# A change to a kernel

A Trainium2 kernel in Tile. Each change is traced through the code before it is run; then its result is given, and at the end why.

## The inputs

From the reference program:

~~~python
D_MODEL = 1024
BATCH = 1
SEQ = 2048
DEPTH = 1
HG_HEADS = 8
HG_DK = 128
HG_DV = D_MODEL // HG_HEADS
HG_CHUNK = 64
RET_HEADS = 8
RET_DV = D_MODEL // RET_HEADS
RET_DK = RET_DV // 2
RET_CHUNK = 128
ROPE_BASE = 10000.0
EPS = 1e-6
HG_Q = HG_HEADS * HG_DK
HG_V = HG_HEADS * HG_DV
RET_Q = RET_HEADS * RET_DK
RET_V = RET_HEADS * RET_DV
SPLITS = [HG_Q, HG_Q, HG_V, HG_V, RET_Q, RET_Q, RET_V, RET_V, D_MODEL, D_MODEL]
D_IN = sum(SPLITS)
kernel_name = "hybrid_hgrn2_retention_gated_block"
_drawn_inputs = setup_inputs
def setup_inputs(seed: int = 0) -> dict:
    key = jax.random.key(seed)
    ks = jax.random.split(key, 12)
    f32 = jnp.float32
    x = jax.random.normal(ks[0], (BATCH, SEQ, D_MODEL), f32)
    c = jax.random.normal(ks[1], (BATCH, D_MODEL), f32)
    norm_g = 1.0 + 0.05 * jax.random.normal(ks[2], (DEPTH, D_MODEL), f32)
    w_ada = 0.5 * D_MODEL ** -0.5 * jax.random.normal(ks[3], (DEPTH, D_MODEL, 3 * D_MODEL), f32)
    b_ada = 0.02 * jax.random.normal(ks[4], (DEPTH, 3 * D_MODEL), f32)
    w_in = D_MODEL ** -0.5 * jax.random.normal(ks[5], (DEPTH, D_MODEL, D_IN), f32)
    hg_lb_logits = 0.5 * jax.random.normal(ks[6], (DEPTH + 1, HG_Q), f32)
    hg_norm_g = 1.0 + 0.05 * jax.random.normal(ks[7], (DEPTH, HG_V), f32)
    ret_norm_g = 1.0 + 0.05 * jax.random.normal(ks[8], (DEPTH, RET_V), f32)
    w_out = D_MODEL ** -0.5 * jax.random.normal(ks[9], (DEPTH, D_MODEL, D_MODEL), f32)
    final_g = 1.0 + 0.05 * jax.random.normal(ks[10], (D_MODEL,), f32)
    return {"x": x, "c": c, "norm_g": norm_g, "w_ada": w_ada, "b_ada": b_ada,
            "w_in": w_in, "hg_lb_logits": hg_lb_logits, "hg_norm_g": hg_norm_g,
            "ret_norm_g": ret_norm_g, "w_out": w_out, "final_g": final_g}
def setup_inputs(seed=0):
    import zlib
    import numpy as np
    out = dict(_drawn_inputs(seed))
    spreads = {}
    factors = {'norm_g': 4.096, 'b_ada': 3.833, 'hg_lb_logits': 8.0, 'hg_norm_g': 8.0, 'ret_norm_g': 8.0}
    for name, (base, spread) in spreads.items():
        noise = np.random.default_rng([zlib.crc32(name.encode()), seed]).standard_normal(out[name].shape)
        drawn = base * np.exp(spread * noise) if base else spread * noise
        out[name] = __import__('jax').numpy.asarray(drawn.astype(out[name].dtype))
    for name, factor in factors.items():
        out[name] = (out[name] * factor).astype(out[name].dtype)
    return out
~~~

## The kernel

This version passes the check below. Parts that the changes do not touch are left out, as marked.

~~~python
from contextlib import ExitStack, contextmanager
from itertools import chain
import concourse.bass as bass
import concourse.tile as tile
from concourse import mybir
from concourse.masks import make_identity
from concourse._compat import with_exitstack
F32 = mybir.dt.float32
F32R = mybir.dt.float32r
I32 = mybir.dt.int32
U8 = mybir.dt.uint8
AF = mybir.ActivationFunctionType
ALU = mybir.AluOpType
AX = mybir.AxisListType
PSUM = bass.MemoryType.PSUM
DRAM = bass.MemoryType.DRAM
EPS = 1e-6
D = 1024
L = 2048
P = 128
KT = D // P
H = 8
NP = H // 2
SB = 1024
NSB = L // SB
BLK = 512
NBLK = SB // BLK
CH = SB // P
NA = 28
# ... lines 30 to 57 stand in the diff
    nc = tc.nc
    V, S, G = nc.vector, nc.scalar, nc.gpsimd
    class InOrder:
        def matmul(self, **kw):
            return tc.keep_in_program_order(nc.tensor.matmul(**kw))
        def transpose(self, **kw):
            return tc.keep_in_program_order(nc.tensor.transpose(**kw))
    PE = InOrder()
    cpool = ctx.enter_context(tc.tile_pool(name="cpool", bufs=1))
    apool = ctx.enter_context(tc.tile_pool(name="apool", bufs=1))
    wpool = ctx.enter_context(tc.tile_pool(name="wpool", bufs=1))
    upool = ctx.enter_context(tc.tile_pool(name="upool", bufs=1))
    dpool = ctx.enter_context(tc.tile_pool(name="dpool", bufs=1, space=DRAM))
    pp = ctx.enter_context(tc.tile_pool(name="pp", bufs=1, space=PSUM))
    small = {"o": 2, "lv": 1, "x0": 1, "x1": 1, "v": 1}
    def bank(name, tag):
        return pp.tile([P, 512], F32, name=name, tag=tag, bufs=small[tag])
    def tmp(name, cols=512):
        return upool.tile([P, cols], F32, name=name, tag="tp", bufs=NTP)
    def dram(name, shape):
        return dpool.tile(shape, F32, name=name, tag=name)
    def const(name, shape, src, dt=F32):
# ... lines 80 to 83 left out
    def const_(name, shape, src, dt=F32):
# ... lines 85 to 87 left out
    NC = 4 * NBLK
# ... lines 89 to 96 left out
        G.tensor_copy(out=dmsk, in_=m32[:, 64:66].unsqueeze(1).broadcast_to([P, NC, 2]))
        for t, src in lates:
            nc.sync.dma_start(out=t, in_=src)
        V.tensor_scalar(out=epsx, in0=epsx, scalar1=float(P), scalar2=None, op0=ALU.mult)
        V.tensor_scalar(out=gnt, in0=gnt, scalar1=float(P) ** 0.5, scalar2=None, op0=ALU.mult)
    ident = cpool.tile([P, P], F32, name="ident", tag="ident")
# ... lines 103 to 108 left out
    xrows = []
    xwhere = [("f", 1)] + [("k", 2)] * 2 + [("q", 2)] * 2 + [("A", NA)] * 3
    for t in range(8):
        tag, bufs = xwhere[t]
        n = {"f": 2 * 513, "k": 1025, "q": 1024, "A": 1024}[tag]
        pool = apool if tag == "A" else upool
        xrows.append(pool.tile([P, n], F32, name=f"xrow{t}", tag=tag, bufs=bufs)[:, 0:1024])
# ... lines 116 to 118 left out
        load_rows(t)
    ng = const("ng", [P, KT], a["ng_t"])
    bad = const("bad", [P, 2 * KT], a["bada_t"])
# ... lines 122 to 127 stand in the diff
    V.tensor_scalar(out=bad[:, KT : 2 * KT], in0=bad[:, KT : 2 * KT], scalar1=1.0, scalar2=None, op0=ALU.add)
    def lower_bounds():
        lbt = tmp("lbt", 4 * H)
        V.tensor_tensor(out=lbt[:, 0:H], in0=lg[:, 0:H], in1=lg[:, H : 2 * H], op=ALU.max)
        V.tensor_tensor(out=lbt[:, H : 2 * H], in0=lg[:, 0:H], in1=lbt[:, 0:H], op=ALU.subtract)
        V.tensor_tensor(out=lbt[:, 2 * H : 3 * H], in0=lg[:, H : 2 * H], in1=lbt[:, 0:H], op=ALU.subtract)
        S.activation(out=lbt[:, H : 3 * H], in_=lbt[:, H : 3 * H], func=AF.Exp)
        V.tensor_tensor(out=lbt[:, 3 * H : 4 * H], in0=lbt[:, H : 2 * H], in1=lbt[:, 2 * H : 3 * H], op=ALU.add)
# ... lines 136 to 141 stand in the diff
            G.tensor_scalar(out=ss, in0=ss, scalar1=n * EPS, scalar2=None, op0=ALU.add)
        else:
            G.tensor_tensor(out=ss, in0=ss, in1=eps, op=ALU.add)
        G.tensor_tensor(out=dst, in0=ss, in1=mhalf.broadcast_to([P, w]), op=ALU.pow)
    epsx = const_("epsx", [P, H], a["epsx"])
# ... lines 147 to 156 stand in the diff
            self.lanes = []
            self.side = []
            self.late = []
# ... lines 160 to 180 left out
        def post(self, wait, fn):
            self.posts.append((self.now + wait, fn))
        def deliver(self, all_=False):
            some = False
            for x in list(self.posts):
                if all_ or x[0] <= self.now:
                    self.posts.remove(x)
                    x[1]()
                    some = True
            return some
# ... lines 191 to 221 left out
    bg = Background()
    held = {}
    def take(tag, cap):
        n = 0
        while held.get(tag, 0) >= cap:
            bg.force()
            n += 1
            if n > 400:
                raise RuntimeError(f"no {tag} is freed")
        if n:
            print("forced", tag, n)
        held[tag] = held.get(tag, 0) + 1
    def give(tag, n=1):
        held[tag] -= n
    combos = {}
    CNAMES = ("A11", "A12", "A22", "S1", "S3", "S2", "S4")
    def halves(t):
        return t[:, 0, :], t[:, 1, :]
    def a_tile(name):
        return halves(apool.tile([P, 2, 512], F32R, name=name, tag="A", bufs=NA))
    def split_into(t, src):
# ... lines 243 to 251 stand in the diff
        use("S3", h21)
        V.tensor_tensor(out=h11, in0=h22, in1=h11, op=ALU.subtract)
        use("S2", h11)
        V.tensor_tensor(out=h12, in0=h12, in1=h11, op=ALU.add)
        use("S4", h12)
    def resident(sb, j):
        def use(nm, src):
# ... lines 259 to 264 stand in the diff
        made = []
        for i in range(2):
            w = apool.tile([P, 1024], F32, name=f"wa{kt}_{i}", tag="A", bufs=NA)
# ... lines 268 to 270 left out
    def row_of_c():
        scb = apool.tile([P, 1024], F32, name="scb", tag="A", bufs=NA)
# ... lines 273 to 284 left out
    def ada(kt, ws, scb):
        m = mods[:, 2 * kt : 2 * kt + 2]
        for i in range(2):
            w = ws[i]
            V.tensor_tensor_reduce(
                out=w, in0=w, in1=scb, scale=1.0, scalar=bad[:, i * KT + kt : i * KT + kt + 1], op0=ALU.mult, op1=ALU.add,
                accum_out=m[:, i : i + 1],
            )
        V.scalar_tensor_tensor(
            out=m[:, 1:2], in0=m[:, 1:2], scalar=float(D) ** 0.5, in1=ng[:, kt : kt + 1], op0=ALU.mult, op1=ALU.mult
        )
        modp[kt], amul[kt] = m[:, 0:1], m[:, 1:2]
    def wsrc(q, b):
        kind, n = QUADS[q][1:]
        k, side = 2 * (b // 2), b % 2
        src, col = {
            "a": (lambda: a["w_a"][n // 2], 2 * (n % 2) + side),
            "v": (lambda: a["w_c"][n // 2], n % 2 + 2 * side),
            "b": (lambda: a["w_b"][n], side),
            "A": (lambda: a["w_d"][n], 2 * side),
            "B": (lambda: a["w_d"][n], 1 + 2 * side),
        }[kind]
# ... lines 307 to 313 stand in the diff
            self.parts = {}
# ... lines 315 to 330 stand in the diff
                nc.scalar.dma_start(out=as_src(t), in_=wsrc(q, {11: 0, 12: 2}.get(b, b)))
                self.nload += 1
        def have(self, q, b):
            while (q, b) not in self.raw:
                if not self.free:
                    raise RuntimeError(f"no weight tile for {QUADS[q]} {b}")
                self.load(0)
            return self.raw[q, b]
        def drop(self, q, b):
            del self.raw[q, b]
            self.free += 1
        def add(self, out, x, y):
            V.tensor_tensor(out=out, in0=x, in1=y, op=ALU.add)
        def split(self, t):
# ... lines 345 to 360 stand in the diff
                    y = [z.rearrange("p (k two h d) -> p two k h d", k=4, h=2, two=2) for z in t]
                    for two in range(2):
                        split_into([z[:, two] for z in y], x[:, two])
# ... lines 364 to 378 stand in the diff
        def pump(self, upto):
            while self.nsplit < min(upto, len(seq)):
                m, q = seq[self.nsplit]
                self.split(halves(wpool.tile([P, 2, 512], F32R, name=f"b{m}_{q}", tag="bw", bufs=NBW)))
    PRIO = 400
    W = Weights()
    ACOMBO = {1: "A11", 2: "A12", 3: "S4", 4: "A22", 5: "S1", 6: "S2", 7: "S3"}
    xb, yb, vb = {}, {}, {}
    def product_step(ps, m, q, j, first, last):
        sb = QUADS[q][0]
        at = combos[sb, ACOMBO[m], j]
        bt = W.parts[m, q]
        at_j = j % 2 * 2 + j // 2
        ls = [z[:, at_j * P : (at_j + 1) * P] for z in bt]
        for n, (x, y) in enumerate(((0, 0), (0, 1), (1, 0))):
            PE.matmul(
                out=ps, lhsT=ls[x], rhs=at[y], start=first and n == 0, stop=last and n == 2,
                skip_group_check=True,
            )
# ... lines 398 to 400 left out
        t = upool.tile([P, 512], F32, name=nm, tag="cc", bufs=NCC)
        S.activation(out=t, in_=ps, func=AF.Copy)
# ... lines 403 to 429 left out
    def xtag(q):
        return f"x{q % 2}"
# ... lines 432 to 449 left out
    hdone, rdone, vsent, rsent, usent, gsent, hfin = {}, {}, {}, {}, {}, {}, {}
    us = {}
    vd = {(h, sb): dram(f"vd{h}_{sb}", [SB, P]) for h in range(H) for sb in range(NSB)}
# ... lines 453 to 464 stand in the diff
            take_a(sb, n, ch, tb, z)
        elif kind == "v":
            take_v(sb, n, ch, tb, z)
        elif kind == "b":
            take_b(sb, n, ch, tb, z)
        else:
            take_g(sb, n, "AB".index(kind), ch, tb, z)
    def take_a(sb, h, ch, tb, z):
# ... lines 473 to 480 left out
            fkq[h, sb] = (f, k, q)
        f, k, q = fkq[h, sb]
# ... lines 483 to 493 stand in the diff
        if (ch, tb) == (0, 1):
            bg.lanes.append(tree(h, sb, f, k, q))
            bg.lanes.append(hgrn_out(h, sb))
    def take_v(sb, h, s, tb, z):
        y = tmp(f"vt{s}_{h}_{sb}_{tb}")
        V.transpose(out=y, in_=z)
        dst = (vdr[h // 2, sb][h % 2] if s else vd[h, sb])[tb * BLK : (tb + 1) * BLK, :]
        def store():
            for i in range(4):
                nc.sync.dma_start(
                    out=dst[:, 32 * i : 32 * i + 32].rearrange("(b a) j -> a b j", a=32),
# ... lines 505 to 511 stand in the diff
    def tables():
        for i, nm in enumerate(("cos", "sin")):
            x, y = tmp(f"tab{i}"), tmp(f"tabt{i}")
# ... lines 515 to 526 left out
    def load_rot(q, tb):
        b = QUADS[q][0] * NBLK + tb
        ct, sn = tmp(f"ct{q}_{tb}"), tmp(f"sn{q}_{tb}")
        sl = slice(b * BLK, (b + 1) * BLK)
        nc.sync.dma_start(out=ct, in_=lin[0, :, sl].unsqueeze(0).broadcast_to([4, 32, BLK]))
        for two in range(2):
            nc.sync.dma_start(
                out=sn[64 * two : 64 * two + 64, :], in_=lin[1 + two, :, sl].unsqueeze(0).broadcast_to([2, 32, BLK])
            )
        rots[tb] = ct, sn
    def take_b(sb, p, s, tb, z):
        b = sb * NBLK + tb
        nm = f"{s}_{p}_{b}"
        ct, sn = rots[tb]
        sw = tmp(f"sw{nm}")
        r = tmp(f"ro{nm}") if (s, tb) == (0, 1) else z
        V.tensor_tensor(out=sw[64:128, :], in0=z[0:64, :], in1=sn[0:64, :], op=ALU.mult)
# ... lines 544 to 566 stand in the diff
        n = 0
        while usent.get((s, h, b), bg.now) > bg.now - 5.0:
            bg.force()
            n += 1
            if n > 400:
# ... lines 572 to 582 stand in the diff
        nm = f"{s}_{h}_{b}"
        if ch == 0:
            sg = tmp(f"sz{nm}")
# ... lines 586 to 593 left out
        else:
            S.activation(out=z, in_=z, func=AF.Sigmoid)
            if tb == 1:
                gpart[1] = z
# ... lines 598 to 606 stand in the diff
        else:
            m = half.pop((h, b))
            V.tensor_tensor(out=m, in0=m, in1=u, op=ALU.add)
# ... lines 610 to 616 stand in the diff
        NU = NBLK
        f0 = upool.tile([P, NU], F32, name=f"f0{nm}", tag="f0", bufs=2)
        V.tensor_copy(out=f0, in_=f[:, :, 0])
        kk = k[:, 0 : NU * 512]
# ... lines 621 to 623 left out
        V.tensor_tensor(out=qk0, in0=q16[:, :, 0], in1=k16[:, :, 0], op=ALU.mult)
# ... lines 625 to 629 left out
        for li in range(7):
# ... lines 631 to 698 left out
            if m == 8:
                for r0 in range(0, P, 32):
# ... lines 701 to 731 stand in the diff
        for i in range(n):
            S.activation(out=junk, in_=pos[i], func=AF.Square, accum_out=ss[:, i : i + 1])
# ... lines 734 to 746 stand in the diff
            nc.sync.dma_start(out=st, in_=std[h])
# ... lines 748 to 776 stand in the diff
                while True:
                    ahead(n)
# ... lines 779 to 782 left out
                po = bank(f"poh{h}_{gc}", "o")
                sl = slice(n * P, (n + 1) * P)
# ... lines 785 to 790 left out
                if gc == 0:
                    V.tensor_copy(out=st, in_=po[:, P : 2 * P])
                elif not last:
# ... lines 794 to 802 stand in the diff
                        hfin[h, sb] = True
                        hnext[0] = (h + 1) % H
# ... lines 805 to 809 left out
    hnext = [0]
    rnext = [(0, 0)]
    def retention(p, sb):
        h0 = 2 * p
        g0 = sb * CH
        while rnext[0] != (sb, p):
            yield True
        rs = upool.tile([P, P], F32, name=f"rs{p}_{sb}", tag="rs", bufs=1)
        if sb:
            nc.sync.dma_start(out=rs, in_=rstd_d[p])
        qks, kzs, vrs, scms, age, u = {}, {}, {}, {}, {}, {}
        rows = [slice(64 * j, 64 * j + 64) for j in range(2)]
        dT = upool.tile([P, 256], F32, name=f"dT{p}_{sb}", tag="dT", bufs=1)
        nc.sync.dma_start(out=dT, in_=a["dT"][:, h0 * P : (h0 + 2) * P])
        def fetch(n):
            g = g0 + n
            qks[n] = upool.tile([P, 2, P], F32, name=f"rqk{p}_{g}", tag="rqk", bufs=NQP)
            sl = slice(n * P, (n + 1) * P)
            nc.sync.dma_start(out=qks[n], in_=rd[p, sb][:, :, sl].rearrange("s p t -> p s t"))
# ... lines 829 to 838 stand in the diff
            while nf < CH and nf <= n + 1:
                b = sb * NBLK + nf // 4
# ... lines 841 to 843 left out
                fetch(nf)
                nf += 1
# ... lines 846 to 856 stand in the diff
            last = g == L // P - 1
# ... lines 858 to 863 stand in the diff
                vb_ = [vrs[m][:, j, :] for j in range(2)]
                po = bank(f"por{p}_{g}", "o")
                pos = [po[:, 0:P], pt[:, 1, P : 2 * P]]
# ... lines 867 to 871 left out
                if not last:
                    for j, r in enumerate(rows):
                        PE.matmul(out=x[r, :], lhsT=kzs[m][:, r], rhs=vb_[j], start=True, stop=True)
# ... lines 875 to 880 stand in the diff
                        out=rs, in0=rs, scalar=gC[:, p : p + 1], in1=x, op0=ALU.mult, op1=ALU.add
                    )
# ... lines 883 to 885 left out
                for j in range(2):
                    PE.matmul(
# ... lines 888 to 900 stand in the diff
                        nc.sync.dma_start(out=rstd_d[p], in_=rs)
            n += 1
# ... lines 903 to 905 left out
        for tb in range(NBLK):
            b = sb * NBLK + tb
            rb = upool.tile([P, 512], F32, name=f"rb{b}", tag="mu", bufs=4)
            for t in range(4):
                ss = upool.tile([P, 2], F32, name=f"xss{b}_{t}", tag="ss", bufs=4)
# ... lines 911 to 950 left out
    def change_h(sb):
        for nm in ("A12", "S1", "A11", "S4", "S2", "S3", "A22"):
            for j in range(4):
# ... lines 954 to 956 left out
                split_into(t, x)
                yield
# ... lines 959 to 973 stand in the diff
        def turned(tb, kt):
            ps = bank(f"xps{tb}_{kt}", ("lv", "v")[tb])
            for n in range(4):
# ... lines 977 to 1031 stand in the diff
        for kt in range(KT):
            w = tmp(f"wg{j}_{kt}")
            nc.sync.dma_start(out=w, in_=a["w_gate"][j, kt])
# ... lines 1035 to 1042 left out
        for _ in range(2):
            yield
        ps = bank(f"gps{j}", "lv")
        PE.matmul(out=ps, lhsT=ones, rhs=acc, start=True, stop=True)
        V.tensor_tensor(out=acc, in0=ps, in1=bgt, op=ALU.add)
        nc.sync.dma_start(out=gated[j], in_=acc)
    def load_wo():
        for nh in range(2):
            gate[nh] = upool.tile([P, 512], F32, name=f"gate{nh}", tag="mu", bufs=4)
            nc.sync.dma_start(out=gate[nh], in_=gated[nh])
            for kt in range(KT):
                w = tmp(f"wr{kt}_{nh}")
                nc.sync.dma_start(out=w, in_=a["w_o"][kt // 2, nh][:, kt % 2, :])
                t = wod[kt, nh] = a_tile(f"wo{kt}_{nh}")
                V.tensor_tensor(out=w, in0=w, in1=gate[nh], op=ALU.mult)
# ... lines 1058 to 1070 left out
    def out_half(t, nh):
        if nh == 0:
            xts[t] = apool.tile([P, 1024], F32, name=f"xo{t}", tag="A", bufs=NA)
            nc.sync.dma_start(out=xts[t], in_=a["x"][t * P : (t + 1) * P, :])
            sss[t] = upool.tile([P, 2], F32, name=f"oss{t}", tag="ss", bufs=4)
        xh = [xts[t][:, i * 512 : (i + 1) * 512] for i in range(2)]
        ss = sss[t]
        fg = pro["fg"]
        ps = bank(f"ops{t}_{nh}", ("x0", "x1", "v")[pro["n"] % 3])
        pro["n"] += 1
        for kt in range(KT):
# ... lines 1082 to 1088 left out
        V.tensor_tensor(out=xh[nh], in0=xh[nh], in1=ps, op=ALU.add)
# ... lines 1090 to 1099 left out
        V.tensor_tensor(out=r[:, 0:1], in0=ss[:, 1:2], in1=ss[:, 0:1], op=ALU.add)
        rstd_of(r[:, 0:1], r[:, 0:1], D)
        S.activation(out=xh[0], in_=xh[0], func=AF.Copy, scale=r[:, 0:1])
        V.scalar_tensor_tensor(
            out=xh[1], in0=xh[1], scalar=r[:, 0:1], in1=fg[:, 512:1024], op0=ALU.mult, op1=ALU.mult
        )
# ... lines 1106 to 1122 stand in the diff
        if QUADS[q] == (1, "a", 5) and m == 1:
            bg.side.append(chain(ada_row(0), ada_row(1)))
        if (m, q) == (1, mid):
            pro["h"] = change_h(1)
        if (m, q - mid) in NEXT:
            some(pro["h"], NEXT[m, q - mid])
        if q == NQ - 1:
# ... lines 1130 to 1133 left out
            if m == 4:
                pro["fg"] = apool.tile([P, 1024], F32, name="fg", tag="A", bufs=NA)
                nc.sync.dma_start(out=pro["fg"], in_=a["fg"].broadcast_to([P, 1024]))
                V.tensor_scalar(
                    out=pro["fg"], in0=pro["fg"], scalar1=float(D) ** 0.5, scalar2=None, op0=ALU.mult
# ... lines 1139 to 1148 stand in the diff
    nm = 1
    for t, nh in order:
        while nm < min(t + 3, L // P):
            if nm == CH:
                bg.drain()
# ... lines 1154 to 1156 left out
    bg.drain()
# ... lines 1158 to 1169 left out
    dT = np.where(rel >= 0, 0.125 / xi[:, :, None], 0.0)
    dT = dT.transpose(1, 0, 2).reshape(P, H * P)
    epsx = (EPS / xi**2).T
    zeta = (np.exp(lg[:, None] * (P - 1.0 - idx)) * 0.125).T
# ... lines 1174 to 1240 left out
~~~

## The check

Each version is built for the chip and then run in the instruction-level simulator with its race detector on. The run must end, and the outputs must be finite and agree with the reference within bounds. A version can fail by a data race, a semaphore race, a deadlock, NaN or inf, wrong values, a read of memory that it has not written, or a refusal by the build. The simulator fills memory that was never written with NaN and refuses most reads of bytes that still belong to an earlier tile. Tile gives a tile its slot at its first write; tiles of one tag take their slots in the order in which the code first writes them, while other ready work may be reordered; a deadlock over slots is found when the kernel is built. The race detector takes semaphore waits and drains, with what follows from them, as order. Queue order serves between TensorE's matmuls and transposes, except in the row-tile case below; on another engine it does not order a compute instruction's write after an earlier compute instruction's read, whatever the distance. It also counts as data races, when nothing orders them, two engines on one PSUM bank and 32-partition quadrant, reads included; two matmuls from different row tiles of one tiling mode into one bank and quadrant; and two Pool instructions in which different Q7 cores both read or both write the same 16 partitions, the cores being counted from each operand's start partition. A wait on an engine's compute instruction covers its earlier compute instructions. Most reads of SBUF or PSUM bytes last written under another tensor's name are refused, padding included.

## Change 1, to the kernel above

~~~diff
--- before.py
+++ after.py
@@ -30,28 +30,21 @@
 NBW = 3
 NR = 5
 NCC = 5
-NTP = 5
+NTP = 4
 NQP = 3
-NVH = 3
-GAP = 7.0
-FIRST = 3
+NVH = 2
+GAP = 8.0
+FIRST = 2
 ORDER = """a0 v0 b0 v1 a1 b1 v2 a2 A0 B0 v3 a3 A1 B1 v4 b2 a4 A2 B2 v5 a5 A3 B3 v6 b3 a6 A4 B4 v7 a7 A5 B5 B6 A6 B7 A7"""
 def all_quads():
     return [(sb, x[0], int(x[1])) for sb in range(NSB) for x in ORDER.split()]
 QUADS = all_quads()
 NQ = len(QUADS)
 def product_order():
-    made = [(5, 0), (3, 0)]
-    for i in range(NQ):
-        nxt = i + 1
-        if i + 1 < FIRST:
-            made += [(6, i), (5, nxt), (7, i), (3, nxt), (4, i)]
-        elif i < FIRST:
-            made += [(6, i), (2, nxt), (7, i), (5, nxt), (4, i)]
-        elif i + 1 < NQ:
-            made += [(1, i), (3, i), (6, i), (2, nxt), (7, i), (5, nxt), (4, i)]
-        else:
-            made += [(1, i), (3, i), (6, i), (7, i), (4, i)]
+    made = [(5, 1), (3, 1), (6, 1)]
+    for i in range(1, NQ):
+        n = i + 1
+        made += [(2, n), (7, i), (1, n), (5, n), (4, i), (3, n), (6, n)] if n < NQ else [(7, i), (4, i)]
     return made
 @with_exitstack
 def tile_hybrid(ctx: ExitStack, tc: tile.TileContext, a: dict, out: bass.AP):
@@ -122,6 +115,7 @@
     lg = const("lg", [P, 2 * H], a["lb_t"])
     lb = cpool.tile([P, H], F32, name="lb", tag="lb")
     omlb = cpool.tile([P, H], F32, name="omlb", tag="omlb")
+    nomlb = cpool.tile([P, H], F32, name="nomlb", tag="nomlb")
     sc = cpool.tile([P, KT], F32, name="sc", tag="sc")
     S.activation(out=sc, in_=cT, func=AF.Sigmoid)
     V.tensor_tensor(out=sc, in0=sc, in1=cT, op=ALU.mult)
@@ -136,6 +130,7 @@
         V.reciprocal(lbt[:, 3 * H : 4 * H], lbt[:, 3 * H : 4 * H])
         V.tensor_tensor(out=lb, in0=lbt[:, H : 2 * H], in1=lbt[:, 3 * H : 4 * H], op=ALU.mult)
         V.tensor_scalar(out=omlb, in0=lb, scalar1=-1.0, scalar2=1.0, op0=ALU.mult, op1=ALU.add)
+        V.tensor_scalar(out=nomlb, in0=lb, scalar1=1.0, scalar2=-1.0, op0=ALU.mult, op1=ALU.add)
     def rstd_of(dst, ss, n, eps=None):
         w = ss.shape[-1]
         if eps is None:
@@ -147,10 +142,9 @@
     gC = const_("gC", [P, NP], a["gC"])
     zeta = const_("zeta", [P, H], a["zeta"])
     gnt = const_("gnt", [P, 2 * H], a["gn"].rearrange("s n (j e) -> e (s n j)", j=2))
-    af = cpool.tile([P, NC, P], F32, name="af", tag="af")
-    G.memset(af, 0.0)
     ad = cpool.tile([P, NC, 32], F32, name="ad", tag="ad")
     G.memset(ad, 0.0)
+    junk = cpool.tile([P, P], F32, name="junk", tag="junk")
     mT_dram = [dram(f"mT{sb}_{b}", [H, P, BLK]) for sb in range(NSB) for b in range(NBLK)]
     class Background:
         def __init__(self):
@@ -243,9 +237,8 @@
         S.activation(out=t[0], in_=src, func=AF.Copy)
         return V.tensor_tensor(out=t[1], in0=src, in1=t[0], op=ALU.subtract)
     def combine(h11, h12, h21, h22, use):
-        use("A11", h11)
-        use("A12", h12)
-        use("A22", h22)
+        for nm, t in (("A11", h11), ("A12", h12), ("A22", h22)):
+            use(nm, t)
         V.tensor_tensor(out=h22, in0=h21, in1=h22, op=ALU.subtract)
         use("S1", h22)
         V.tensor_tensor(out=h21, in0=h11, in1=h21, op=ALU.subtract)
@@ -259,6 +252,9 @@
             t = combos[sb, nm, j] = a_tile(f"{nm}_{sb}_{j}")
             split_into(t, src)
         return use
+    def sums_of(sb, j):
+        use = resident(sb, j)
+        return lambda nm, src: use(nm, src) if nm[0] == "S" else None
     modp, amul = {}, {}
     mods = cpool.tile([P, 2 * KT], F32, name="mods", tag="mods")
     def ada_load(kt):
@@ -307,7 +303,7 @@
         return src()[k : k + 2, :, :, col * P : (col + 1) * P].rearrange("k p i c -> p i k c")
     def as_src(t):
         return t.rearrange("p (i k c) -> p i k c", k=2, i=2)
-    seq = [(m, q) for q in range(FIRST) for m in (1, 2)] + product_order()
+    seq = [(1, 1), (2, 1)] + product_order()
     class Weights:
         def __init__(self):
             self.raw = {}
@@ -315,16 +311,16 @@
             self.nload = 0
             self.nsplit = 0
             self.free = NR
-            self.order = [(q, m + 10) for q in range(FIRST) for m in (1, 2)]
+            self.order = [(1, 11), (1, 12)]
             for m, q in seq:
-                want = {2: (2,), 5: (0, 1), 3: (3,)}.get(m, ())
+                want = {2: (2,), 1: (0,), 5: (1,), 3: (3,)}.get(m, ())
                 if q < FIRST:
                     want = {5: (0, 1), 3: (3,), 6: (2,)}.get(m, ())
                 self.order += [(q, b) for b in want]
         def tile(self, nm):
             self.free -= 1
             return wpool.tile([P, 512], F32, name=nm, tag="r", bufs=NR)
-        def load(self, reserve=1):
+        def load(self, reserve=0):
             while self.nload < len(self.order) and self.free > reserve:
                 q, b = self.order[self.nload]
                 t = self.raw[q, b] = self.tile(f"w{q}_{b}")
@@ -345,16 +341,12 @@
             m, q = seq[self.nsplit]
             have = self.have
             with tc.high_priority(offset=PRIO):
+                first = q < FIRST
                 if m == 5:
-                    b11, b12 = have(q, 0), have(q, 1)
-                    if not self.free:
-                        raise RuntimeError("no tile for a sum of weights")
-                    z = self.raw[q, 5] = self.tile(f"wz{q}")
-                    self.add(z, b11, b12)
+                    self.add(have(q, 0), have(q, 0), have(q, 1))
                 elif m == 6:
-                    self.add(have(q, 5), have(q, 5), have(q, 3))
-                first = q < FIRST
-                b = {1: 11 if first else 0, 2: 12 if first else 2, 3: 3, 4: 2, 5: 5, 6: 5, 7: 1}[m]
+                    self.add(have(q, 0), have(q, 0), have(q, 3))
+                b = {1: 11 if first else 0, 2: 12 if first else 2, 3: 3, 4: 2, 5: 0, 6: 0, 7: 1}[m]
                 src = have(q, b)
                 if QUADS[q][1] == "b":
                     x = src.rearrange("p (k h two d) -> p two k h d", k=4, h=2, two=2)
@@ -364,15 +356,13 @@
                 else:
                     split_into(t, src)
                 if m == 6:
-                    self.add(have(q, 2), have(q, 2), have(q, 5))
+                    self.add(have(q, 2), have(q, 2), have(q, 0))
                     self.add(have(q, 1), have(q, 1), have(q, 3))
             if m == 6:
-                self.drop(q, 5)
+                self.drop(q, 0)
                 self.drop(q, 3)
-            if m in (1, 7, 4) or first and m == 2:
+            if m in (7, 4) or first and m < 3:
                 self.drop(q, b)
-            if m == 5 and first:
-                self.drop(q, 0)
             self.parts[m, q] = t
             self.nsplit += 1
             self.load()
@@ -453,12 +443,13 @@
     vdr = {(p, sb): dram(f"vdr{p}_{sb}", [2, SB, P]) for p in range(NP) for sb in range(NSB)}
     ud = {(s, h, b): dram(f"ud{s}_{h}_{b}", [P, 512]) for s in range(2) for h in range(H) for b in range(2 * NSB)}
     rd = {(p, sb): dram(f"rd{p}_{sb}", [2, P, SB]) for p in range(NP) for sb in range(NSB)}
-    kzd = {(p, sb): dram(f"kzd{p}_{sb}", [SB, P]) for p in range(NP) for sb in range(NSB)}
     std = [dram(f"std{h}", [P, P]) for h in range(H)]
     rstd_d = [dram(f"rsd{p}", [P, P]) for p in range(NP)]
     gated = dram("gated", [2, P, 512])
     fkq = {}
+    seq_q = [0]
     def deliver(q, ch, tb, z):
+        seq_q[0] = q
         sb, kind, n = QUADS[q]
         b = sb * NBLK + tb
         if kind == "a":
@@ -483,11 +474,12 @@
         sg = tmp(f"sg{h}_{sb}_{ch}_{tb}")
         S.activation(out=sg, in_=z, func=AF.Sigmoid)
         if ch == 0:
-            V.tensor_scalar(
-                out=f[:, tb, 0:512], in0=sg, scalar1=omlb[:, h : h + 1], scalar2=lb[:, h : h + 1], op0=ALU.mult, op1=ALU.add
+            S.activation(
+                out=f[:, tb, 0:512], in_=sg, func=AF.Identity, scale=omlb[:, h : h + 1], bias=lb[:, h : h + 1]
             )
-            V.tensor_scalar(
-                out=k[:, tb * 512 : (tb + 1) * 512], in0=f[:, tb, 0:512], scalar1=-1.0, scalar2=1.0, op0=ALU.mult, op1=ALU.add
+            S.activation(
+                out=k[:, tb * 512 : (tb + 1) * 512], in_=sg, func=AF.Identity, scale=nomlb[:, h : h + 1],
+                bias=omlb[:, h : h + 1],
             )
         else:
             V.tensor_tensor(out=q[:, tb * 512 : (tb + 1) * 512], in0=z, in1=sg, op=ALU.mult)
@@ -505,7 +497,7 @@
                     in_=y[32 * i : 32 * i + 32, :].rearrange("a (b j) -> a b j", j=32),
                 )
             vsent[s, h, sb * NBLK + tb] = bg.now
-        bg.post(3.0, store)
+        bg.post(5.0, store)
         if (s, tb) == (0, 1) and h % 2:
             bg.lanes.insert(0, retention(h // 2, sb))
     lin = dram("lin", [3, 32, L])
@@ -544,23 +536,13 @@
         V.tensor_tensor(out=sw[0:64, :], in0=z[64:128, :], in1=sn[64:128, :], op=ALU.mult)
         V.tensor_tensor(out=r, in0=z, in1=ct, op=ALU.mult)
         V.tensor_tensor(out=r, in0=r, in1=sw, op=ALU.add)
-        if s == 1:
-            V.transpose(out=sw, in_=r)
         def store():
             dst = rd[p, sb][s].rearrange("(h two d) t -> two h d t", two=2, d=32)[:, :, :, tb * BLK : (tb + 1) * BLK]
             for two in range(2):
                 nc.sync.dma_start(out=dst[two], in_=r[64 * two : 64 * two + 64, :])
-            if s == 1:
-                kz = kzd[p, sb][tb * BLK : (tb + 1) * BLK, :]
-                for i in range(4):
-                    c0 = (i % 2) * 64 + (i // 2) * 32
-                    nc.sync.dma_start(
-                        out=kz[:, c0 : c0 + 32].rearrange("(b a) j -> a b j", a=32),
-                        in_=sw[32 * i : 32 * i + 32, :].rearrange("a (b j) -> a b j", j=32),
-                    )
             rsent[s, p, b] = bg.now
-        bg.post(4.0, store)
-    gpart, mus, half = {}, {}, {}
+        bg.post(6.0, store)
+    gpart, mus, uts, half, waits = {}, {}, {}, {}, {}
     def fetch_u(q, tb):
         sb, kind, h = QUADS[q]
         s, b = "AB".index(kind), sb * NBLK + tb
@@ -572,11 +554,13 @@
                 raise RuntimeError(f"no u {s} {h} {b}")
         if n:
             print("forced u", s, h, b, n)
-        ut = mus[s, tb] = upool.tile([P, 512], F32, name=f"mu{s}_{h}_{b}", tag="mu", bufs=4)
-        for i in range(4):
-            nc.sync.dma_start(
-                out=ut[32 * i : 32 * i + 32, :].rearrange("e (c j t) -> e c j t", c=4, j=4),
-                in_=ud[s, h, b].rearrange("(j e) (c i t) -> i e c j t", j=4, c=4, i=4)[i],
+        ut = mus[h, s, tb] = upool.tile([P, 512], F32, name=f"mu{s}_{h}_{b}", tag="mu", bufs=4)
+        nc.sync.dma_start(out=ut, in_=ud[s, h, b])
+    def turned_u(h, s, tb, tag):
+        ps = uts[h, s, tb] = bank(f"uT{h}_{s}_{tb}", tag)
+        for c in range(4):
+            PE.transpose(
+                out=ps[:, c * P : (c + 1) * P], in_=mus[h, s, tb][:, c * P : (c + 1) * P], identity=ident
             )
     def take_g(sb, h, s, ch, tb, z):
         b = sb * NBLK + tb
@@ -598,9 +582,15 @@
                 return
             g = gpart.pop(0)
             V.tensor_tensor(out=g, in0=g, in1=z, op=ALU.mult)
-        u = mus.pop((s, tb))
+        if tb == 0:
+            meet(sb, h, s, tb, g)
+        else:
+            waits[0] = (xtag(seq_q[0]), h, s, tb, lambda: meet(sb, h, s, tb, g))
+    def meet(sb, h, s, tb, g):
+        b = sb * NBLK + tb
+        u = mus.pop((h, s, tb))
         V.scalar_tensor_tensor(
-            out=u, in0=g, scalar=gnt[:, s * H + h : s * H + h + 1], in1=u, op0=ALU.mult, op1=ALU.mult
+            out=u, in0=g, scalar=gnt[:, s * H + h : s * H + h + 1], in1=uts.pop((h, s, tb)), op0=ALU.mult, op1=ALU.mult
         )
         if (h, b) not in half:
             half[h, b] = u
@@ -610,7 +600,7 @@
             def store():
                 nc.sync.dma_start(out=mT_dram[b][h], in_=m)
                 msent[h, b] = bg.now
-            bg.post(3.0, store)
+            bg.post(8.0, store)
     msent = {}
     def tree(h, sb, f, k, q):
         nm = f"{h}_{sb}"
@@ -701,31 +691,17 @@
                     S.activation(out=af[r0 : r0 + 32, :, r0 : r0 + 32], in_=ad[r0 : r0 + 32], func=AF.Copy)
         tl = upool.tile([P, NC], F32, name=f"tl{nm}", tag="tl", bufs=2)
         V.tensor_copy(out=tl.rearrange("p (j c) -> p j c", j=NU), in_=f[:, :, 0:4])
-        ff = f.rearrange("p j t -> p (j t)")[:, 0 : NU * 512]
-        placed = kk.rearrange("p (c d) -> p c d", c=NC)
-        age = {}
+        give("f")
+        yield
         for bb in range(NBLK):
-            V.transpose(out=ff[:, bb * 512 : (bb + 1) * 512], in_=kk[:, bb * 512 : (bb + 1) * 512])
-            dk = dpool.tile([P, 512], F32, name=f"dk{nm}_{bb}", tag="dk", bufs=2 * NBLK)
-            def fetch(bb=bb, dk=dk):
-                for j in range(4):
-                    nc.sync.dma_start(
-                        out=placed[32 * j : 32 * j + 32, 4 * bb : 4 * bb + 4, :].rearrange("r c (i t) -> r c i t", i=4),
-                        in_=dk.rearrange("(i r) (c j t) -> j r c i t", i=4, c=4, j=4)[j],
-                    )
-                age[bb] = bg.now
-            def store(bb=bb, dk=dk, fetch=fetch):
-                nc.sync.dma_start(out=dk, in_=ff[:, bb * 512 : (bb + 1) * 512])
-                if bb == NBLK - 1:
-                    give("f")
-                bg.post(4.0, fetch)
-            bg.post(4.0 + 2.0 * bb, store)
-        for bb in range(NBLK):
-            while bb not in age or bg.now < age[bb] + 9.0:
-                yield True
-            us[h, sb * NBLK + bb] = (q, kk, tl, f0)
-            yield True
-    def normed(pos, dsts, nm, junk, eps=None):
+            yield
+            ps = bank(f"kT{nm}_{bb}", "lv")
+            ks = kk[:, bb * 512 : (bb + 1) * 512]
+            for c in range(4):
+                PE.transpose(out=ps[:, c * P : (c + 1) * P], in_=ks[:, c * P : (c + 1) * P], identity=ident)
+            S.activation(out=ks, in_=ps, func=AF.Copy)
+            us[h, sb * NBLK + bb] = (q, kk, tl, f0, bg.now)
+    def normed(pos, dsts, nm, eps=None):
         n = len(pos)
         ss = upool.tile([P, 2], F32, name=f"ss{nm}", tag="ss", bufs=4)
         rr = upool.tile([P, 2], F32, name=f"rr{nm}", tag="rr", bufs=4)
@@ -734,13 +710,12 @@
         rstd_of(rr[:, 0:n], ss[:, 0:n], P, eps)
         for i in range(n):
             S.activation(out=dsts[i], in_=pos[i], func=AF.Copy, scale=rr[:, i : i + 1])
-    def turn_u(s, h, b, u):
-        y = tmp(f"ut{s}_{h}_{b}")
-        V.transpose(out=y, in_=u.rearrange("p c e -> p (c e)"))
+    def send_u(s, h, b, c, u):
         def store():
-            nc.sync.dma_start(out=ud[s, h, b], in_=y)
-            usent[s, h, b] = bg.now
-        bg.post(3.0, store)
+            nc.sync.dma_start(out=ud[s, h, b][:, (c - 1) * P : (c + 1) * P], in_=u.rearrange("p c e -> p (c e)"))
+            if c == 3:
+                usent[s, h, b] = bg.now
+        bg.post(5.0, store)
     def hgrn_out(h, sb):
         st = upool.tile([P, P], F32, name=f"st{h}_{sb}", tag="st", bufs=2)
         if sb:
@@ -748,29 +723,34 @@
         vs, age = {}, {}
         def fetch(n):
             b = sb * NBLK + n // 4
-            vs[n] = upool.tile([P, P], F32, name=f"vh{h}_{sb}_{n}", tag="vh", bufs=NVH)
-            nc.sync.dma_start(out=vs[n], in_=vd[h, sb][n * P : (n + 1) * P, :])
-            age[n] = bg.now
+            t = upool.tile([P, 2, P], F32, name=f"vh{h}_{sb}_{n}", tag="vh", bufs=NVH)
+            nc.sync.dma_start(out=t, in_=vd[h, sb][n * P : (n + 2) * P, :].rearrange("(c t) e -> t c e", t=P))
+            for c in range(2):
+                vs[n + c] = t[:, c, :]
+                age[n + c] = bg.now
         nf = 0
         def ahead(n):
             nonlocal nf
-            while nf < CH and nf <= n + 1:
+            while nf < CH and nf <= n + 2:
                 t = vsent.get((0, h, sb * NBLK + nf // 4))
-                if t is None or t > bg.now - 5.0:
+                if t is None or t > bg.now - 6.0:
                     return
                 fetch(nf)
-                nf += 1
+                nf += 2
         for bb in range(NBLK):
             b = sb * NBLK + bb
-            while (h, b) not in us:
+            while (h, b) not in us or (bb == 0 and h != hnext[0]):
                 if bb == 0 and h == hnext[0]:
                     ahead(0)
                 yield True
-            q, ktok, tl, f0 = us[h, b]
+            q, ktok, tl, f0, made = us[h, b]
+            while bg.now < made + 5.0:
+                yield True
             if b:
                 V.tensor_scalar(out=st, in0=st, scalar1=f0[:, bb : bb + 1], scalar2=None, op0=ALU.mult)
-            u = upool.tile([P, 4, P], F32, name=f"uh{h}_{b}", tag="uh", bufs=1)
             for cc in range(4):
+                if cc % 2 == 0:
+                    u = upool.tile([P, 2, P], F32, name=f"uh{h}_{b}_{cc}", tag="uh", bufs=2)
                 n = 4 * bb + cc
                 gc = 4 * b + cc
                 last = gc == L // P - 1
@@ -794,9 +774,10 @@
                     V.scalar_tensor_tensor(
                         out=st, in0=st, scalar=tl[:, n : n + 1], in1=po[:, P : 2 * P], op0=ALU.mult, op1=ALU.add
                     )
-                normed([o], [u[:, cc, :]], f"h{h}_{gc}", po[:, 2 * P : 3 * P])
+                normed([o], [u[:, cc % 2, :]], f"h{h}_{gc}")
+                if cc % 2:
+                    send_u(0, h, b, cc, u)
                 if cc == 3:
-                    turn_u(0, h, b, u)
                     if bb == NBLK - 1:
                         give("q")
                         give("k")
@@ -829,10 +810,8 @@
             age[n] = bg.now
         def fetch_v(n):
             g = g0 + n
-            kzs[n] = upool.tile([P, P], F32, name=f"rkz{p}_{g}", tag="rkz", bufs=2)
             vrs[n] = upool.tile([P, 2, P], F32, name=f"vr{p}_{g}", tag="vr", bufs=2)
             sl = slice(n * P, (n + 1) * P)
-            nc.sync.dma_start(out=kzs[n], in_=kzd[p, sb][sl, :])
             nc.sync.dma_start(out=vrs[n], in_=vdr[p, sb][:, sl, :].rearrange("j t e -> t j e"))
         n = nf = 0
         while n <= CH:
@@ -846,11 +825,6 @@
             if n < CH and (n not in age or bg.now < age[n] + 6.0):
                 yield True
                 continue
-            if n:
-                for j, r in enumerate(rows):
-                    S.activation(
-                        out=kzs[n - 1][:, r], in_=kzs[n - 1][:, r], func=AF.Copy, scale=zeta[:, h0 + j : h0 + j + 1]
-                    )
             if n < CH:
                 fetch_v(n)
             m, g = n - 1, g0 + n - 1
@@ -858,6 +832,8 @@
             pt = pp.tile([P, 2, 512], F32, name=f"rt{p}_{g0 + n}", tag="rt", bufs=1)
             x = pt[:, 0, P : 2 * P]
             if n < CH:
+                kz = pt[:, 1, 2 * P : 3 * P]
+                PE.transpose(out=kz, in_=qks[n][:, 1, :], identity=ident)
                 for j, r in enumerate(rows):
                     PE.matmul(out=pt[:, j, 0:P], lhsT=qks[n][r, 1, :], rhs=qks[n][r, 0, :], start=True, stop=True)
             if n:
@@ -875,6 +851,9 @@
             if n < CH:
                 scms[n] = upool.tile([P, 2, P], F32, name=f"scm{p}_{g0 + n}", tag="scm", bufs=2)
                 V.tensor_tensor(out=scms[n], in0=pt[:, :, 0:P], in1=dT.rearrange("p (j t) -> p j t", j=2), op=ALU.mult)
+                kzs[n] = upool.tile([P, P], F32, name=f"rkz{p}_{g0 + n}", tag="rkz", bufs=2)
+                for j, r in enumerate(rows):
+                    S.activation(out=kzs[n][:, r], in_=kz[:, r], func=AF.Copy, scale=zeta[:, h0 + j : h0 + j + 1])
             if n:
                 if g and not last:
                     V.scalar_tensor_tensor(
@@ -888,13 +867,13 @@
                         out=pos[j], lhsT=scms[m][:, j], rhs=vb_[j], start=g == 0, stop=True, skip_group_check=True
                     )
                 b = g // 4
-                if m % 4 == 0:
+                if m % 2 == 0:
                     for j in range(2):
-                        u[j] = upool.tile([P, 4, P], F32, name=f"ur{h0 + j}_{b}", tag="ur", bufs=2)
-                normed(pos, [u[j][:, m % 4, :] for j in range(2)], f"r{p}_{g}", po[:, 2 * P : 3 * P], epsx[:, h0 : h0 + 2])
-                if m % 4 == 3:
+                        u[j] = upool.tile([P, 2, P], F32, name=f"ur{h0 + j}_{g}", tag="ur", bufs=4)
+                normed(pos, [u[j][:, m % 2, :] for j in range(2)], f"r{p}_{g}", epsx[:, h0 : h0 + 2])
+                if m % 2:
                     for j in range(2):
-                        turn_u(1, h0 + j, b, u[j])
+                        send_u(1, h0 + j, b, m % 4, u[j])
                 if m == CH - 1:
                     rnext[0] = (sb, p + 1) if p + 1 < NP else (sb + 1, 0)
                     if not last:
@@ -959,15 +938,14 @@
     def opening():
         was = {0: ada_load(0)}
         scb = row_of_c()
-        W.load()
         was[4] = ada_load(4)
         for t in range(4, 8):
             load_rows(t)
-        rs = {}
+        sqj = upool.tile([P, 1024], mybir.dt.bfloat16, name="sqj", tag="tp", bufs=NTP)
+        raws = {}
         def stats(t):
             ss = upool.tile([P, 2], F32, name=f"x0ss{t}", tag="ss", bufs=4)
-            sq = pp.tile([P, 2, 512], F32, name=f"x0sq{t}", tag="rt", bufs=1)
-            S.activation(out=sq.rearrange("p a b -> p (a b)"), in_=xrows[t], func=AF.Square, accum_out=ss[:, 0:1])
+            S.activation(out=sqj, in_=xrows[t], func=AF.Square, accum_out=ss[:, 0:1])
             r = upool.tile([P, 2], F32, name=f"x0r{t}", tag="rr", bufs=4)
             rstd_of(r[:, 0:1], ss[:, 0:1], D)
             S.activation(out=xrows[t], in_=xrows[t], func=AF.Copy, scale=r[:, 0:1])
@@ -977,55 +955,105 @@
                 PE.transpose(
                     out=ps[:, n * P : (n + 1) * P], in_=xrows[4 * tb + n][:, kt * P : (kt + 1) * P], identity=ident
                 )
-            x = tmp(f"h0_{tb}_{kt}")
+            if tb:
+                x = tmp(f"h0_{tb}_{kt}")
+            elif kt == 3:
+                x = upool.tile([P, 512], F32, name="h0_3", tag="cc", bufs=NCC)
+            elif kt == 7:
+                x = tmp("h0_7")
+            else:
+                if kt < 4:
+                    raws[kt] = apool.tile([P, 2, 512], F32, name=f"h0_{kt}", tag="A", bufs=NA)
+                x = raws[kt % 4][:, kt // 4, :]
             S.activation(out=x, in_=ps, func=AF.Identity, scale=amul[kt], bias=modp[kt])
             return x
+        def split_a(tb, kt, x):
+            if kt < 4 and tb:
+                t = [upool.tile([P, 512], F32R, name=f"A21_{kt}_{i}", tag="mu", bufs=4) for i in range(2)]
+                split_into(t, x)
+                return t
+            nm = "A22" if tb else ("A11", "A12")[kt // 4]
+            t = combos[0, nm, kt % 4] = a_tile(f"{nm}_0_{kt % 4}")
+            split_into(t, x)
+            return t
+        hs, ats = {}, {}
+        KO = [0, 4, 1, 5, 2, 6, 3, 7]
+        def prepare(tb, s):
+            kt = KO[s]
+            if tb == 0:
+                ada(kt, was.pop(kt), scb)
+            hs[tb, kt] = turned(tb, kt)
+            ats[tb, kt] = split_a(tb, kt, hs[tb, kt])
+        def plain_step(ps, b, at, kt):
+            j = kt % 4
+            at_j = j % 2 * 2 + j // 2
+            ls = [z[:, at_j * P : (at_j + 1) * P] for z in plain[b]]
+            for n, (x, y) in enumerate(((0, 0), (0, 1), (1, 0))):
+                PE.matmul(
+                    out=ps, lhsT=ls[x], rhs=at[y], start=kt == KO[0] and n == 0, stop=kt == KO[-1] and n == 2,
+                    skip_group_check=True,
+                )
+        def part_tile(nm, tag, bufs):
+            return [upool.tile([P, 512], F32R, name=f"{nm}_{x}", tag=tag, bufs=bufs) for x in range(2)]
         for t in range(4):
             stats(t)
-        hs = {}
-        KO = [0, 4, 1, 5, 2, 6, 3, 7]
-        for i in range(2 * FIRST):
-            m, q = seq[i]
-            if i < NBW:
-                t = halves(wpool.tile([P, 2, 512], F32R, name=f"b{m}_{q}", tag="bw", bufs=NBW))
+        plain = {}
+        def plain_split(b):
+            w = W.tile(f"wp{b}")
+            nc.scalar.dma_start(out=as_src(w), in_=wsrc(0, b))
+            if b < 3:
+                t = halves(wpool.tile([P, 2, 512], F32R, name=f"bp{b}", tag="bw", bufs=NBW))
             else:
-                tag, bufs = ("cc", NCC) if i < NBW + 2 else ("ur", 2)
-                t = [upool.tile([P, 512], F32R, name=f"b{m}_{q}_{x}", tag=tag, bufs=bufs) for x in range(2)]
-            W.split(t)
-        for s, kt in enumerate(KO):
+                t = part_tile("bp3", "cc", NCC)
+            split_into(t, w)
+            W.free += 1
+            plain[b] = t
+        for b in (0, 1):
+            plain_split(b)
+        prepare(0, 0)
+        for b in (2, 3):
+            plain_split(b)
+        W.load()
+        W.split(part_tile("b1_1", "cc", NCC))
+        W.split(halves(upool.tile([P, 2, 512], F32R, name="b2_1", tag="af", bufs=1)))
+        two = pp.tile([P, 2, 512], F32, name="c01_y1", tag="rt", bufs=1)
+        acc = {(0, 0): bank("c00", "o"), (1, 0): bank("c10", "o"), (1, 1): bank("c11", "x0"), (0, 1): two[:, 0, :]}
+        xb[1], yb[1] = bank("x1", "x1"), two[:, 1, :]
+        for s in range(KT + 2):
+            if s < 2:
+                for t in (4 + 2 * s, 5 + 2 * s):
+                    stats(t)
             if s + 2 < KT:
                 was[KO[s + 2]] = ada_load(KO[s + 2])
-            ada(kt, was.pop(kt), scb)
-            hs[0, kt] = turned(0, kt)
-            if s == 1:
-                for t in range(4, 8):
-                    stats(t)
-                hs[1, 0] = turned(1, 0)
-            if s:
-                hs[1, kt] = turned(1, kt)
-            if s % 2:
-                j = s // 2
-                combine(hs.pop((0, j)), hs.pop((0, 4 + j)), hs.pop((1, j)), hs.pop((1, 4 + j)), resident(0, j))
-                if s == 1:
-                    two = pp.tile([P, 2, 512], F32, name="xy2", tag="rt", bufs=1)
-                    xb[0], yb[0] = bank("x0", "x0"), bank("y0", "o")
-                    xb[1], yb[1] = bank("x1", "x1"), bank("y1", "o")
-                    xb[2], yb[2] = two[:, 0, :], two[:, 1, :]
-                for q in range(FIRST):
-                    product_step(xb[q], 1, q, j, j == 0, j == 3)
-                    product_step(yb[q], 2, q, j, j == 0, j == 3)
-        for q in range(FIRST):
-            W.parts.pop((1, q))
-            W.parts.pop((2, q))
+            if s + 1 < KT:
+                prepare(0, s + 1)
+            if 0 <= s - 1 < KT:
+                prepare(1, s - 1)
+            if s < KT:
+                kt = KO[s]
+                for ch in range(2):
+                    plain_step(acc[ch, 0], 2 * (kt // 4) + ch, ats[0, kt], kt)
+                m, j = 1 + kt // 4, kt % 4
+                product_step(yb[1] if m == 2 else xb[1], m, 1, j, j == 0, j == 3)
+            if s >= 2:
+                kt = KO[s - 2]
+                for ch in range(2):
+                    plain_step(acc[ch, 1], 2 * (kt // 4) + ch, ats[1, kt], kt)
+                if kt >= 4:
+                    j = kt - 4
+                    combine(hs.pop((0, j)), hs.pop((0, 4 + j)), hs.pop((1, j)), hs.pop((1, 4 + j)), sums_of(0, j))
+        for m in (1, 2):
+            W.parts.pop((m, 1))
+        after(2, 1)
         lower_bounds()
+        for ch, tb in ((0, 0), (1, 0), (1, 1), (0, 1)):
+            deliver(0, ch, tb, acc[ch, tb])
+        after(1, 1)
         late_consts()
         tables()
-        load_rot(2, 0)
-        for q in range(FIRST):
-            after(2, q)
-            if q == 0:
-                after(1, q)
     opening()
+    af = upool.tile([P, NC, P], F32, name="af", tag="af", bufs=1)
+    G.memset(af, 0.0)
     gate, wod, mts, xts, sss, pro = {}, {}, {}, {}, {}, {}
     def ada_row(j):
         acc = upool.tile([P, 512], F32, name=f"acc{j}", tag="mu", bufs=4)
@@ -1106,17 +1134,25 @@
         for i in range(2):
             nc.sync.dma_start(out=out[t * P : (t + 1) * P, i * 512 : (i + 1) * 512], in_=xh[i])
         del mts[t], xts[t]
+    def meet_last():
+        tag, h, s, tb, fn = waits.pop(0)
+        turned_u(h, s, tb, tag)
+        fn()
     def some(gen, n):
         for _ in range(n):
             next(gen, None)
     NEXT = {(1, 0): 4, (3, 0): 4, (6, 0): 4, (2, 1): 4, (7, 0): 4, (4, 0): 4, (1, 1): 4}
     mid = max(i for i, q in enumerate(QUADS) if q[0] == 0)
-    for i in range(2 * FIRST, len(seq)):
+    for i in range(2, len(seq)):
         m, q = seq[i]
         kind = QUADS[q][1]
+        if m == 6 and 0 in waits:
+            meet_last()
+        if kind in "AB" and m == 6:
+            turned_u(QUADS[q][2], "AB".index(kind), 0, "v")
         if kind in "AB" and m in (2, 1):
             fetch_u(q, 2 - m)
-        if kind == "b" and m in (1, 6) and q >= FIRST:
+        if kind == "b" and m in (2, 6):
             load_rot(q, m // 6)
         if QUADS[q] == (0, "a", 5) and m == 1:
             bg.side.append(next_h(1))
@@ -1139,10 +1175,7 @@
                 )
                 out_m(0)
         product(i)
-        if q < FIRST and m == 5 and q:
-            after(1, q)
-        if (m, q) == (6, 2):
-            load_rot(2, 1)
+    meet_last()
     pro["n"] = 0
     T0 = 2
     order = [(t, nh) for nh in range(2) for t in range(T0)] + [(t, nh) for t in range(T0, L // P) for nh in range(2)]
~~~

### Trace

**Step 1. The hunks in order.**
- Constants: `NTP` 5→4 (tag "tp"), `NVH` 3→2, `FIRST` 3→2. `product_order` is rewritten.
- `nomlb` is new. `af` leaves cpool for upool tag "af". `junk` is an SBUF tile.
- `combine` is regrouped and `sums_of` added.
- Weights: no fifth tile, sums made in place, `reserve=0`, and `want` changed.
- `deliver` records `seq_q`. `take_a` uses ACT Identity for f and k.
- `take_v` store delay. `take_b` loses `kzd` and its transpose.
- u is sent untransposed and turned by PE in banks "v" and x (`turned_u`, `meet`, `waits`).
- `tree` turns k by PE in "lv". `hgrn_out` fetches v in pairs.
- `retention` turns k in the "rt" tile. `opening` is rebuilt.
- Main loop: starts at 2, `load_rot` at m 2 and 6, `meet_last`.

**Step 2. Weight tiles, NR = 5.** Do in-place sums run out of tiles? `order` begins (1,11),(1,12),(1,0),(1,1),(1,3),(1,2), then for q=2: 2,0,1,3. `load` fills five. Splitting (1,1) drops 11 and loads (1,2); splitting (2,1) drops 12 and loads (2,2). At (6,1), 0 and 3 are dropped, and (2,0),(2,1) come in. (7,1) drops 1 and (2,3) comes in; (4,1) drops 2 and the next q's 2 comes in. Splits (1,2),(5,2) read b0 before and after `self.add(have(q, 0), have(q, 0), have(q, 1))`, and m=1 precedes m=5 in `made`. Every `have` finds its tile; `if m in (7, 4) or first and m < 3:` closes the count.

**Step 3. f and k.** f = omlb·sg + lb. k = nomlb·sg + omlb, with `nomlb` = lb − 1 = −omlb, so k = 1 − f. `lower_bounds()` writes `nomlb` before `deliver(0, ...)`; the earlier `after(2, 1)` concerns q=1, a "v" quad that does not use it. The values agree.

**Step 4. u by PE.** `send_u` with c=1 writes columns 0:256, with c=3 columns 256:512, of `ud` as [token, c·128+e]. `turned_u` transposes each 128 block, giving [e, token], which is what `meet` multiplies. `usent` is set only with c=3, posted after c=1 with the same delay. `meet` reads one PSUM input, `uts`, besides `g`; whether `g` can lie in PSUM is in left-out lines. For tb=1, `waits[0]` is set after m=4 of q and popped at m=6 of q+1; the new order has (4,i) before (6,n), so no overwrite.

**Step 5. k in tree and retention.** `ks` block c becomes [token, d], the earlier `placed` layout. In retention, `rd` rows are (h two d), so the transpose's columns are too, and `kzs[m][:, r]` still picks head j. The score matmuls of row tiles 0 and 64 go to `pt[:, 0]` and `pt[:, 1]`, separate banks, and `kz` is a full-height transpose into bank 1. The PSUM page says `first_mm` clears bits, not data, so `kz` stays readable after the next score matmul's start. `kzs[n]` is written before the next trip's use as `kzs[m]`. Closed.

**Step 6. vh pairs.** n=0 fetches 0 and 2; n=2 fetches 4 when chunks 0 and 1 are done; n=4 fetches 6. Two slots suffice, by `nf <= n + 2`.

**Step 7. Tag "tp" in the opening, four slots.** `sqj` lives to s=1. The tb=1 tiles: s=1 makes kt 0, s=2 kt 4, s=3 kt 1, then the combine for j=0 frees 0 and 4. At s=7 the live ones are 2, 6, 3 and `h0_7`: four. At s=8: 3, 7 and `h0_7`. It fits exactly.

**Step 8. Tag "tp" in a "b" quad, four slots.** For q=2 (b0), `if kind == "b" and m in (2, 6): load_rot(q, m // 6)` calls `load_rot(2, 0)` before product (2,2), making ct0 and sn0. At m=6, before `product(i)`, `load_rot(2, 1)` makes ct1 and sn1. Are ct0 and sn0 finished by then?

When is (ch, tb) = (1, 0) delivered? `ACOMBO` gives 3:"S4", 5:"S1", 6:"S2", 1:"A11", and weights 5, 6, 3 are b11/b12 sums and b3. This is the Winograd scheme, in which (1,0) is made from P1, P6, P5 and P3. It cannot exist before P6. The gate path agrees: `turned_u(..., 0, "v")` is called at m == 6, and `meet` for tb=0 pops `uts` when ch=1 arrives. The delivery code itself is left out, but no order can hand over (1,0) without product 6.

So after product (6,2), `take_b` for (1,0) runs with `ct, sn = rots[0]`, and asks for `sw = tmp(...)`. It is the fifth tile while ct0, sn0, ct1 and sn1 are held.

**Step 9. Can any of the four free a slot first?**
- sn0 is read by `V.tensor_tensor(out=sw[64:128, :], in0=z[0:64, :], in1=sn[0:64, :]...)`, the very instruction that first writes sw.
- ct0 is read by `V.tensor_tensor(out=r, in0=z, in1=ct...)`. For (1,0), `r` is `z`, so this overwrites z, which the two sw instructions read; it must follow them.
- sn1 and ct1 are read at (1,1) and (0,1). The (1,1) reads of sn1 write the next sw, of the same tag and later in order; its ct1 read again overwrites z after that sw.

Might sw be written before ct1? Tiles of one tag are first written in code order, and ct1 and sn1 are written by `load_rot`'s DMAs, before sw. Reordering of other ready work cannot help.

With `NTP = 5` the same peak is exactly five (ct0, sn0, ct1, sn1, sw), which fits. Removing `V.transpose(out=sw, in_=r)` shortens sw's life after delivery but does not lower this peak. The wait is circular: sw waits for a slot, and every holder waits for sw.

**Step 10. Remaining places.** `af` reuses the slot of `b2_1`, both 4096 bytes per partition; its memset follows the opening in code, and `b2_1` is last read in `opening`. The `mu` tag at A5 B5 B6 holds A5's two halves, B5 tb1 and B6 tb0, four slots; the next needs only A5's posted store, which depends on no later mu tile. `junk` is written by ACT alone in the printed lines. Whether a lane touches `af` during the opening lies in left-out lines.

**Step 11. Weighing.** Values, weights, PSUM layout and prefetch trace cleanly. The fault is in tag "tp": four rotary tiles fill all four slots before the (1,0) delivery of the first "b" quad needs sw. It holds on every schedule and is met when the build allocates slots. The forecast is a deadlock over slots, reported by the build; the residual doubt is the unseen delivery code.

Verdict before the run: it deadlocks (chance of passing: 14 in 100).

### Result

The version deadlocked.

~~~text
DeadlockException: Deadlock detected!
Tile dT1_0_3696 (needed by I-3697, InstDMACopy from kernel.py::804) is waiting for a slot of tag 'dT' of pool 'upool' (bufs=1); all of that tag's slots are held by dT0_0_1650.
Tile sw1_0_0_1233 (needed by I-1234, InstTensorTensor from kernel.py::535) is waiting for a slot of tag 'tp' of pool 'upool' (bufs=4); all of that tag's slots are held by ct2_0_896, ct2_1_1162, sn2_0_897, sn2_1_1163.
Tile vh0_0_4_1727 (needed by I-1728, InstDMACopy from kernel.py::727) is waiting for a slot of tag 'vh' of pool 'upool' (bufs=2); all of that tag's slots are held by vh0_0_0_962, vh0_0_2_964.
Tile w5_2_1517 (needed by I-1518, InstDMACopy from kernel.py::327) is waiting for a slot of tag 'r' of pool 'wpool' (bufs=5); all of that tag's slots are held by w3_2_997, w4_0_1391, w4_1_1393, w4_2_1326, w4_3_1453.
Tile f2_0_2629 (needed by I-2632, InstMemset from kernel.py::471) is waiting for a slot of tag 'f' of pool 'upool' (bufs=1); all of that tag's slots are held by f1_0_1538.
Tile y4_1472 (needed by I-1476, InstMatmult from kernel.py::55) is waiting for a slot of tag 'x0' of pool 'pp' (bufs=1); all of that tag's slots are held by x2_993.
Tile b5_4_1490 (needed by I-1492, InstActivation from kernel.py::237) is waiting for a slot of tag 'bw' of pool 'wpool' (bufs=3); all of that tag's slots are held by b1_4_1473, b2_4_1417, b7_3_1450.
If the tiles on a line above must be live at the same time, raise bufs= for their tag or give some of them another tag.
  line 1270, in kernel: with _tile.TileContext(nc) as tc:
~~~

## Trying a fix

Steps 8 and 9 found it: sw1_0_0_1233 is the (1,0) scratch, and ct2_0_896, sn2_0_897, ct2_1_1162 and sn2_1_1163 fill the four "tp" slots. Loading the second pair at m 7, after (1,0) and before (1,1), keeps `NTP = 4`.

~~~diff
--- before.py
+++ after.py
@@ -1153,5 +1153,5 @@
         if kind in "AB" and m in (2, 1):
             fetch_u(q, 2 - m)
-        if kind == "b" and m in (2, 6):
+        if kind == "b" and m in (2, 7):
             load_rot(q, m // 6)
         if QUADS[q] == (0, "a", 5) and m == 1:
~~~

At (1,0) the tag then holds ct0, sn0 and sw; at (0,1) it holds ct1, sn1, sw and r, exactly four. `m // 6` still gives 1, and product (2,q+1) lies between products 6 and 7. The other message lines are likely downstream. The risks are a delivery later than that in left-out lines, or a second fault that this deadlock hid; a pass is more likely than not. Chance of passing: 70 in 100.

The patched version deadlocked.

~~~text
DeadlockException: Deadlock detected!
Tile gate0_20082 (needed by I-20083, InstDMACopy from kernel.py::1080) is waiting for a slot of tag 'mu' of pool 'upool' (bufs=4); all of that tag's slots are held by mu0_7_2_20041, mu0_7_3_20080, mu1_7_2_19884, mu1_7_3_19923.
Tile sz0_7_2_20125 (needed by I-20126, InstActivation from kernel.py::570) is waiting for a slot of tag 'tp' of pool 'upool' (bufs=4); all of that tag's slots are held by wr0_0_20084, wr1_0_20090, wr2_0_20096, wr3_0_20102.
Tile uT7_1_1_20209 (needed by I-20210, InstMatmult from kernel.py::57) is waiting for a slot of tag 'x0' of pool 'pp' (bufs=1); all of that tag's slots are held by x70_19925.
If the tiles on a line above must be live at the same time, raise bufs= for their tag or give some of them another tag.
  line 1270, in kernel: with _tile.TileContext(nc) as tc:
~~~

### A second try, on top of the first

The first fault is gone; one that it hid now shows. In A7, mu0_7_2, mu0_7_3, mu1_7_2 and mu1_7_3 fill the four "mu" slots, so gate0_20082 waits. Its readers wr0_0_20084 to wr3_0_20102 fill "tp" and cannot finish without gate0. A7's (0,0) delivery then lacks a slot for sz0_7_2_20125, and without it no meet frees a "mu" slot: a circle. `NTP = 4` set it off; a fifth slot would likely have served sz. The "x0" line (uT7_1_1_20209, x70_19925) is likely downstream. The gates need slots independent of A7. Raising either count costs space; tag "af" (8 x 128 x 4 = 4096 bytes) holds both gates, and `fetch_u` has already awaited head 7's last u, after which `af` is likely unused.

~~~diff
--- before.py
+++ after.py
@@ -1076,6 +1076,7 @@
         nc.sync.dma_start(out=gated[j], in_=acc)
     def load_wo():
+        gates = upool.tile([P, 2, 512], F32, name="gates", tag="af", bufs=1)
         for nh in range(2):
-            gate[nh] = upool.tile([P, 512], F32, name=f"gate{nh}", tag="mu", bufs=4)
+            gate[nh] = gates[:, nh, :]
             nc.sync.dma_start(out=gate[nh], in_=gated[nh])
             for kt in range(KT):
~~~

Both gate halves fit the 4096-byte slot exactly, so no space is added, and their loads no longer wait for A7. The wr tiles can then drain and leave "tp" to sz0_7_2, after which the meets free "mu". Each half is written whole before it is read. What remains is a late use of `af`, or of the "A" slots for wo, in left-out lines, and any race that only the simulator can show; a pass is somewhat more likely than not. Chance of passing: 64 in 100.

The patched version passed the check.

The run confirms that both deadlocks are gone; nothing was run on a chip. The patch cures the fault with `NTP = 4` kept. It gives up some prefetch distance: block 1's rotary tables are requested at m 7, two products later than before. That `af` is unused when the gates arrive, and that a fifth "tp" slot would have served `sz0_7_2`, were guesses at left-out lines; the pass agrees with the first and does not test the second, nor that `NTP = 4` set the second deadlock off.

## Why change 1 failed

The rule is in the check's text and the messages: a tile waits until a slot of its tag is freed, and tiles of one tag are first written in code order. A request therefore cannot be met when every holder's last use must follow it. Before the change, the first "b" quads to use `load_rot` at m 1 and 6 reached the same peak of five, and `NTP = 5` held it.

The second fault joins two tags. Tiles that hold every slot of one tag may all wait for a tile of another tag only if the slot that tile needs can be freed without a further tile of the first. Here the weight tiles in "tp" waited for a gate in "mu", and "mu" could be freed only through a delivery that needs "tp". Giving the gates a slot outside "mu" breaks the circle. Before the change `NTP` was 5, which likely left that delivery a slot.

On a chip. The build stops while the instructions are being ordered, so no program exists and nothing reaches a chip.

On a chip. The build stops while the instructions are being ordered, so no program exists and nothing reaches a chip.

The trace in hindsight. The forecast was right, and Steps 8 and 9 decided it. Step 8 inferred, with the delivery code left out, that (1, 0) follows product 6; the message, and the way the first patch cleared it, bear that out.

Step 10 counted the "mu" tag only around A5 B5 B6. It did not count the gates of `load_wo`, which ask for the same tag while A7 and B7 hold it, so the second deadlock went unseen. Steps 4 and 10 left open where `g` lies and whether a lane touches `af` early. The first failure settled neither; the pass of the patched version shows that neither fails the check.

To carry over. When a change lowers a tag's `bufs`, adds tiles to a tag, or moves their first writes or last uses, recount the tiles live at each request of that tag to the end of the kernel, prefetched ones included, and check whether any holder can be released without the tile being requested, also where the holder waits for a tile of another tag.
